# A change to a kernel

A Trainium2 kernel in raw Bass. Each change is traced through the code before it is run; then its result is given, and at the end why.

## The inputs

From the reference program:

~~~python
D_MODEL = 1024
BATCH = 1
SEQ = 256
DEPTH = 2
HEAD_DIM = 64
N_MIX_HEADS = D_MODEL // HEAD_DIM
A_Q_HEADS = N_MIX_HEADS // 2
A_KV_HEADS = 2
B_Q_HEADS = N_MIX_HEADS - A_Q_HEADS
B_KV_HEADS = 2
MIX_WIDTH = (A_Q_HEADS + B_Q_HEADS) * HEAD_DIM
QA_W = A_Q_HEADS * HEAD_DIM
KVA_W = A_KV_HEADS * HEAD_DIM
QB_W = B_Q_HEADS * HEAD_DIM
KVB_W = B_KV_HEADS * HEAD_DIM
IN_WIDTH = QA_W + 2 * KVA_W + QB_W + 2 * KVB_W
SPLITS = [QA_W, QA_W + KVA_W, QA_W + 2 * KVA_W, QA_W + 2 * KVA_W + QB_W,
          QA_W + 2 * KVA_W + QB_W + KVB_W]
BLOCK = 128
WINDOW = 128
GRID_W = 64
ROPE_THETA = 10000.0
ROPE_FREQS = HEAD_DIM // 4
PEER_HEADS = 8
PEER_NKEYS = 128
PEER_EXPERTS = PEER_NKEYS * PEER_NKEYS
PEER_DKEY = 256
PEER_TOPK = 16
PEER_CHUNK = 128
DEEPNORM_ALPHA = (2.0 * DEPTH) ** 0.25
DEEPNORM_BETA = (8.0 * DEPTH) ** -0.25
LN_EPS = 1e-5
RMS_EPS = 1e-6
NEG_INF = -1e30
DEPTH_2 = 1
CTX_LEN = 256
H_RET = 4
RET_DK = 128
RET_DV = 128
RET_W = H_RET * RET_DV
H_GDN = 4
def setup_inputs(seed=0):
    out = dict(first_inputs(seed))
    for name, value in second_inputs(seed + 1).items():
        if name != "x":
            out[name + "_2"] = value
    return out
def setup_inputs(seed=0):
    import zlib
    import numpy as np
    out = dict(_drawn_inputs(seed))
    spreads = {}
    factors = {'qn_g': 5.567,
     'kn_g': 4.302,
     'sink': 8.0,
     'gn_a_g': 3.649,
     'gn_b_g': 3.804,
     'norm_mix_post_2': 4.389,
     'norm_ffn_post_2': 6.248,
     'ret_gn_w_2': 5.081,
     'gdn_norm_w_2': 3.755}
    for name, (base, spread) in spreads.items():
        noise = np.random.default_rng([zlib.crc32(name.encode()), seed]).standard_normal(out[name].shape)
        drawn = base * np.exp(spread * noise) if base else spread * noise
        out[name] = jnp.asarray(drawn.astype(out[name].dtype))
    for name, factor in factors.items():
        out[name] = (out[name] * factor).astype(out[name].dtype)
    return out
~~~

## The kernel

This version passes the check below. Parts that the changes do not touch are left out, as marked.

~~~python
import concourse.bass as bass
from concourse import mybir
from contextlib import ExitStack
from itertools import chain
P = 128
ALU = mybir.AluOpType
ACT = mybir.ActivationFunctionType
F32 = mybir.dt.float32
U32 = mybir.dt.uint32
AX = mybir.AxisListType.X
T, D, NC_ = 256, 1024, 2
LAYERS = 2
NEXP = 16384
# ... lines 14 to 34 left out
        self.e, self.sem, self.at, self.n, self.seen = e, sem, at, 0, {}
    def wait_ge(self, sem, value):
        if value and self.seen.get(sem.num, 0) < value:
            self.seen[sem.num] = value
            self.e.wait_ge(sem, value)
    def done(self, ins, *names):
        ins.then_inc(self.sem, 1)
        self.n += 1
        self.tell(*names)
    def tell(self, *names):
        for name in names:
            self.at.put(name, self.sem, self.n)
class Vector(Engine):
    def tt(self, o, a, b, op, *names, chain=True):
        if chain:
            self.wait_ge(self.sem, self.n)
        self.done(self.e.tensor_tensor(o, a, b, op), *names)
    def ts(self, o, a, s1, s2, op0, op1, *names, chain=True):
        if chain:
            self.wait_ge(self.sem, self.n)
        if op1 is None:
            self.done(self.e.tensor_scalar(o, a, s1, None, op0), *names)
        else:
            self.done(self.e.tensor_scalar(o, a, s1, s2, op0, op1), *names)
    def stt(self, o, a, s, b, op0, op1, *names, chain=True):
        if chain:
            self.wait_ge(self.sem, self.n)
        self.done(self.e.scalar_tensor_tensor(out=o, in0=a, scalar=s, in1=b, op0=op0, op1=op1), *names)
# ... lines 63 to 65 left out
    def cp(self, o, a, *names):
        self.wait_ge(self.sem, self.n)
        self.done(self.e.tensor_copy(o, a), *names)
    def fill(self, o, x, *names):
        self.wait_ge(self.sem, self.n)
        self.done(self.e.memset(o, x), *names)
# ... lines 72 to 76 left out
        self.done(self.e.max(out=o, in_=a), *names)
# ... lines 78 to 83 left out
        self.done(self.e.match_replace(out=o, in_to_replace=m, in_values=a, imm_value=x), *names)
class Scalar(Engine):
    def act(self, o, a, f, *names, chain=True, **k):
        if chain:
            self.wait_ge(self.sem, self.n)
        self.done(self.e.activation(o, a, f, **k), *names)
    def cp(self, o, a, *names):
        self.act(o, a, ACT.Copy, *names)
class Gpsimd(Engine):
    def tt(self, o, a, b, op, *names):
        self.wait_ge(self.sem, self.n)
        self.done(self.e.tensor_tensor(o, a, b, op), *names)
# ... lines 96 to 99 left out
        self.held, self.turn = [None] * 8, list(range(8))
# ... lines 101 to 107 left out
    def mm(self, o, lhsT, rhs, start=True, stop=True):
        return self.e.matmul(o, lhsT, rhs, start=start, stop=stop, skip_group_check=True)
    def tr(self, o, src, ident):
        return self.e.transpose(o, src, ident)
def bc(a, axis, n):
    u = a.unsqueeze(axis)
    s = list(u.shape)
    s[axis] = n
    return u.to_broadcast(s)
def heads(a, n):
    return a.rearrange("p (h x) -> p h x", h=n)
# ... lines 119 to 126 left out
def run(*gens):
    for _ in together(*gens):
        pass
# ... lines 130 to 156 stand in the diff
            return ar(o[name], 1024 * n).rearrange(form, **k)
        self.x, self.tag, self.ar, self.t = x, "x" if x else "ctx", ar, t
        self.row_blocks, self.conv_blocks, self.conv_blocks2 = rows, convs, convs2
        self.Rk, self.Rv = (v(n, 1, "p (c n) -> p c n", c=2) for n in ("Rk", "Rv"))
# ... lines 161 to 180 left out
        two = lambda o, n: ar(o, n).rearrange("p (c n) -> p c n", c=2)
# ... lines 182 to 200 left out
def build(nc, d, out):
    import numpy as np
    ctx = ExitStack()
    with ctx:
        def sb(name, n, dt=F32):
            return ctx.enter_context(nc.sbuf_tensor(name, [P, n], dt))
        def sem(name):
            return ctx.enter_context(nc.semaphore(name))
# ... lines 209 to 212 left out
        gath_sems = [sem(f"gather{i}_landed") for i in range(GATHERS)]
        expert_sems = [[[sem(f"expert{w}_{i}_{x}_loaded") for x in ("up", "down")] for i in range(EXPERT_BUFFERS)]
                       for w in range(2)]
        xg_sems = [[sem(f"rows{w}_{i}_landed") for i in range(4)] for w in range(2)]
# ... lines 217 to 223 left out
        ring = sb("ring", RING * 1024)
        arena = sb("arena", ARENA)
        cst = sb("cst", CONST_COLS)
# ... lines 227 to 233 stand in the diff
        def tile_of(*name):
            return banks[where.get(name, 0)]
# ... lines 236 to 240 left out
        ident = C("ident")
# ... lines 242 to 247 left out
        def ar(o, n):
            assert o + n <= ARENA
            return arena[:, o:o + n]
        def R(i, k):
            return ring[:, i * 1024:(i + k) * 1024]
        smalls = {n: sm(d[n].shape[1]) for n in ("qn_g", "kn_g", "sink", "a_log", "dt_bias", "ret_decay",
                                                  "b_mod", "cvec", "conv", "norm_cols")}
# ... lines 255 to 263 left out
        modT, cmT = sm(48), sm(16)
        gsx, gsc, gs2 = sm(8), sm(8), sm(8)
        t16, cs = sm(16), sm(16)
        csv = cs.rearrange("p (k s) -> p k s", k=8)
        nm = smalls["norm_cols"]
        rd = smalls["ret_decay"]
        at = Counts()
        S4 = ar(20480, 2048).rearrange("p (s n) -> p s n", s=4)
        ctx_side = Side(False, ar, {"Rk": 9600, "Rv": 10624, "GG": 11648, "GkT": 13696}, 16768,
                        [("Rk", 0, 0), ("Rv", 1, 16)], [(0, "Gk", 0, 4), (1, "Gv", 16, 8)])
        ctx_rows = ar(11648, 2048).rearrange("p (c n) -> p c n", c=2)
        hcT = ar(14720, 2048).rearrange("p (k t) -> p k t", k=8)
# ... lines 276 to 289 stand in the diff
                      [(1, "Gv", 8, 8)])
        moe_side = MoeSide(ar, modT, iu)
# ... lines 292 to 294 left out
        def BG(i):
            return R(0 if i % 2 == 0 else 16, 4)
        def tensor_program(pe):
            def fresh(*name, among=range(8)):
                b, old = pe.bank(*name, among=among)
                if old:
                    pe.wait_ge(*at("out", *old))
                return b
# ... lines 303 to 339 left out
            def attention(l):
# ... lines 341 to 375 left out
                def softmax(br, c, lane):
# ... lines 377 to 395 left out
                    for i0 in range(0, 16, 4):
                        pe.wait_ge(*at("out", "pT", l, br, c, i0))
# ... lines 398 to 422 left out
            def peer(l, background):
# ... lines 424 to 431 left out
                def queries(i, c):
                    b = fresh("q", l, i, c)
                    pe.wait_ge(*at("loaded", "wq", l, i))
# ... lines 435 to 443 left out
                def scores(c, hf):
                    for j in (2 * hf, 2 * hf + 1):
                        b = fresh("s", l, c, j)
                        pe.wait_ge(*at("loaded", "keys", l))
                        pe.wait_ge(*at("out", "q", l, j, c))
                        for m in range(4):
                            hp = 4 * j + m
# ... lines 451 to 510 stand in the diff
                                       among=among)
                if not s.x:
# ... lines 513 to 522 left out
            def conv_features(s, xT, kinds, at_, among, *ready):
# ... lines 524 to 549 left out
            def gdn_chunk(s, dr, c, TT, among):
# ... lines 551 to 561 left out
                for cc in range(2):
                    pe.wait_ge(*at("out", s.tag, "Gk", "T", cc, 0))
# ... lines 564 to 644 left out
            def context_states():
                s = ctx_side
                def lane(dr):
                    TT, kd = ctx_lanes[dr]
                    for c in ((0, 1) if dr == 0 else (1, 0)):
                        yield from gdn_chunk(s, dr, c, TT, LATE)
                        yield from ret_chunk(s, dr, c, kd, None, LATE)
                return together(lane(0), lane(1))
# ... lines 653 to 706 left out
            def moe():
# ... lines 708 to 776 left out
                def experts(wave, steps, first_load, more):
                    def turn(s):
                        for k0 in (0, 4):
                            b = fresh("xT", wave, s, k0, among=rest)
                            pe.wait_ge(*at("rows", wave, s))
                            turn4(b, lambda k: m.xg[s % 4][:, k * P:(k + 1) * P], k0, "xT", wave, s, k0)
# ... lines 783 to 828 left out
                for x in range(2):
                    pe.wait_ge(*at("first wave", x))
                over = pe.e.value_load(flag[0:1, 0:1], min_val=0, max_val=1)
                first, seen = pe.n, dict(pe.seen)
# ... lines 833 to 835 left out
                with pe.e.Else():
                    pe.e.sem_inc(pe.sem, pe.n - first)
                pe.seen = seen
                add_gated("ffn", ar(12544, 1024))
# ... lines 840 to 849 stand in the diff
                v.wait_ge(*at("ps", *name))
                v.cp(o, tile_of(*name)[:, :], ("out", *name))
# ... lines 852 to 868 left out
            def turned_affine(dst, tag, s1, s2):
                for c in range(2):
                    yield
                    v.wait_ge(*at("ps", *tag, c, 0))
                    for j in range(4):
# ... lines 874 to 893 stand in the diff
                proj = ar(0, 3072).rearrange("p (c n) -> p c n", c=2)
# ... lines 895 to 935 left out
                def softmax(br, c, lane):
# ... lines 937 to 945 left out
                    for k in range(4):
                        yield
                        if br == 1:
                            v.wait_ge(*at("ps", "sc", l, br, c, k))
                            x = S[:, k * 512:(k + 1) * 512]
                            v.stt(x, tile_of("sc", l, br, c, k)[:, :], 0.125, x, ALU.mult, ALU.add,
                                  ("out", "sc", l, br, c, k))
                    if br == 0:
                        v.wait_ge(*at("out", "sc", l, br, c, 3))
# ... lines 955 to 969 left out
                    v.wait_ge(*at("ps", "pv", l, br, c))
                    v.tt(heads(mix[:, c, br * 512:(br + 1) * 512], 8), heads(tile_of("pv", l, br, c)[:, :], 8),
                         bc(den, 2, 64), ALU.mult, ("out", "pv", l, br, c))
# ... lines 973 to 995 left out
            def topk(groups, n, vals, ids, src, alt):
                for i in range(groups):
                    x, y = src[:, i * n:(i + 1) * n], alt[:, i * n:(i + 1) * n]
                    a, b = vals[:, i * 16:i * 16 + 8], vals[:, i * 16 + 8:i * 16 + 16]
                    v.max8(a, x)
                    v.index8(ids[:, i * 16:i * 16 + 8], a, x)
# ... lines 1002 to 1007 stand in the diff
                tv, f1, f2, x1, x2 = (ar(8480 + 64 * i, 64) for i in range(5))
                ii, pos, pu = iu[:, 0:128], iu[:, 128:192], iu[:, 192:256]
                s8 = asm["s8"]
                s = 2 * l + 1
                take_kt(hT, ("hT", s), 0, 0)
                def route(q):
                    c, hf = UNITS[q]
# ... lines 1015 to 1106 stand in the diff
                col = C("col")
                v.ts(dcol[:, 0:1], col, -1.0, 127.0, ALU.mult, ALU.add)
# ... lines 1109 to 1198 left out
            def gdn_chunk(s, dr, c, TT, smalls3):
# ... lines 1200 to 1265 left out
                if s.x:
                    O = s.Ogdn[:, c, :]
# ... lines 1268 to 1271 left out
                v.tt(S, S, tile_of(*g, "S")[:, :], ALU.add, ("out", *g, "S"))
            def ret_chunk(s, dr, c, kd, qe, Dret):
# ... lines 1274 to 1276 left out
                if s.x:
# ... lines 1278 to 1280 left out
                    O = s.Oret[:, c, :]
# ... lines 1282 to 1296 left out
                v.tt(S, S, tile_of(*g, "S")[:, :], ALU.add, ("out", *g, "S"))
# ... lines 1298 to 1308 left out
            def context_states():
                s = ctx_side
                def lane(dr):
                    TT, kd = ctx_lanes[dr]
                    for c in ((0, 1) if dr == 0 else (1, 0)):
                        yield from gdn_chunk(s, dr, c, TT, gsm[dr])
                        yield from ret_chunk(s, dr, c, kd, None, None)
                yield from together(lane(0), lane(1))
                v.tell(("used", "ctx lanes"))
# ... lines 1318 to 1416 left out
            def moe():
# ... lines 1418 to 1525 left out
                    def turn(s):
                        v.wait_ge(*at("ps", "xT", wave, s, 0))
                        if s >= 2:
                            v.wait_ge(*at("ps", "up", wave, s - 2))
                        for j in range(4):
                            v.ts(m.XT[s % 2][:, j * P:(j + 1) * P], tile_of("xT", wave, s, 0)[:, j * P:(j + 1) * P],
                                 gs2[:, j:j + 1], m.sh2[:, j:j + 1], ALU.mult, ALU.add, ("out", "xT", wave, s, 0), chain=False)
# ... lines 1533 to 1569 left out
                for x in range(2):
                    v.wait_ge(*at("first wave", x))
# ... lines 1572 to 1578 left out
                with v.e.Else():
                    v.e.sem_inc(v.sem, v.n - first)
# ... lines 1581 to 1592 left out
            v.tell(("used", "ln0"))
            decays()
# ... lines 1595 to 1604 stand in the diff
                a.wait_ge(*at("ps", *name))
                a.cp(o, tile_of(*name)[:, :], ("out", *name))
# ... lines 1607 to 1630 left out
            def squares(s, c, scratch):
                a.wait_ge(*at("cent", s, c))
                a.act(scratch, h[:, c, :], ACT.Square, ("sq", s, c), accum_out=st["ss"][:, c:c + 1])
# ... lines 1634 to 1638 left out
            def attention(l):
# ... lines 1640 to 1650 left out
                def softmax(br, c, lane):
                    S = ar(8192 + 2048 * lane, 2048)
                    mx, den, snk = (ar(19712 + 24 * lane + 8 * i, 8) for i in range(3))
                    for k in range(4):
                        yield
                        if br == 0:
                            a.wait_ge(*at("ps", "sc", l, br, c, k))
                            a.act(S[:, k * 512:(k + 1) * 512], tile_of("sc", l, br, c, k)[:, :], ACT.Copy,
                                  ("out", "sc", l, br, c, k), scale=0.125)
# ... lines 1660 to 1676 left out
            def peer(l, background):
# ... lines 1678 to 1683 left out
                def scores(c, hf):
                    for j in (2 * hf, 2 * hf + 1):
                        take(SC[:, (4 * c + j) * 512:(4 * c + j + 1) * 512], "s", l, c, j)
                def exp_of(q):
# ... lines 1688 to 1693 stand in the diff
                        queries(2 * hf, c)
# ... lines 1695 to 1719 stand in the diff
                a.act(sc8["ea"], smalls["a_log"], ACT.Exp)
                a.act(cd, rd, ACT.Exp, scale=128.0)
                a.wait_ge(*at("decay"))
                a.act(dec, dec, ACT.Exp, ("decays",))
            def row_features(s):
                for name, _, _ in s.row_blocks:
# ... lines 1726 to 1728 left out
                    for c in range(2):
                        a.wait_ge(*at("ps", s.tag, name, c))
                        a.act(X[:, c, :], tile_of(s.tag, name, c)[:, :], ACT.Copy, ("out", s.tag, name, c),
                              scale=P ** -0.5 if name == "Rk" else 1.0)
# ... lines 1733 to 1748 left out
            def conv_features(s, kinds, at_):
# ... lines 1750 to 1752 left out
                for kind, name, area, f0 in kinds:
                    for _ in range(3):
                        yield
                    for m0 in (0, 2):
                        if last:
                            a.wait_ge(*at("silu", s.tag, last))
# ... lines 1759 to 1826 left out
            def context_states():
                s = ctx_side
                def lane(dr):
                    TT, kd = ctx_lanes[dr]
                    for c in ((0, 1) if dr == 0 else (1, 0)):
                        yield from gdn_chunk(s, dr, c, TT, gsm[dr])
                        yield from ret_chunk(s, dr, c, None)
                return together(lane(0), lane(1))
# ... lines 1835 to 1887 left out
            def moe():
# ... lines 1889 to 1935 left out
                for x in range(2):
                    a.wait_ge(*at("first wave", x))
                over = a.e.value_load(flag[0:1, 0:1], min_val=0, max_val=1)
                first, seen = a.n, dict(a.seen)
                with a.e.If(over > 0):
                    experts(1, AGAIN, 48)
                with a.e.Else():
                    a.e.sem_inc(a.sem, a.n - first)
                a.seen = seen
                for c in range(2):
                    a.wait_ge(*at("y sum", c))
                add_gated("ffn", m.sums[0], ar(12544, 2048).rearrange("p (c n) -> p c n", c=2))
            for c in range(2):
                squares(0, c, ar(0, 1024))
            decays()
# ... lines 1951 to 1960 stand in the diff
            def rsqrt(x, after, *name):
                g.wait_ge(*at(*after))
                g.tt(x, x, mhalf[:, 0:x.shape[-1]], ALU.pow, name)
            def attention(l):
# ... lines 1965 to 1981 left out
                for c in range(2):
# ... lines 1983 to 2008 stand in the diff
            counts = [0] * GATHERS
# ... lines 2010 to 2066 left out
            def context_states():
                s = ctx_side
                def lane(dr):
                    for c in ((0, 1) if dr == 0 else (1, 0)):
                        yield from gdn_chunk(s, dr, c, ctx_lanes[dr][0])
                        yield
                return together(lane(0), lane(1))
# ... lines 2074 to 2089 left out
            def moe():
# ... lines 2091 to 2094 left out
                def experts(wave, steps, at_):
                    index = lambda table, s: bass.IndirectOffsetOnAxis(ap=table[:, at_ + s:at_ + s + 1], axis=0)
                    def fetch(s):
# ... lines 2098 to 2104 left out
                        at.put(("rows", wave, s), xg_sems[wave][s % 4], 16 * (s // 4 + 1))
# ... lines 2106 to 2130 left out
                for x in range(2):
                    g.wait_ge(*at("first wave", x))
# ... lines 2133 to 2137 left out
                rsqrt(st["rs"][:, 0:2], ("ffn", "var"), "ffn", "rstd")
            rsqrt(st["rs"][:, 0:2], ("var", 0, 0), "rstd", 0, 0)
# ... lines 2140 to 2149 stand in the diff
                for name in after:
                    sp.wait_ge(*at(*name))
# ... lines 2152 to 2155 left out
            def block(i, k, src, *names, after=(), sems=ring_sems):
                load(R(i, k)[:, 0:src.shape[-1]], src, sems[i], *names, after=after)
            def row(i, r, *names, after=()):
# ... lines 2159 to 2161 left out
            def modulate(blocks, before):
                for i in blocks:
                    block(0 if i % 2 == 0 else 16, 4, d["w_mod"][i], ("loaded", "w_mod", i),
                          after=[("used", "w_mod", i - 2) if i - blocks[0] > 1 else before[i % 2]])
            def ctx_block(i, name, before):
                block(0 if i % 2 == 0 else 16, 4, d["w_in2"][i], ("loaded", "ctx", name), after=[before])
# ... lines 2168 to 2172 left out
            for name in ("b_mod", "cvec", "conv", "norm_cols"):
                load(smalls[name], d[name], s_in, ("inputs",))
# ... lines 2175 to 2181 stand in the diff
                block(12, 4, d["w_o"][l, 0], ("loaded", "w_o", l, 0),
                      after=[*last, ("used", "ln2", 0)] if l else ())
                block(16, 4, d["w_o"][l, 1], ("loaded", "w_o", l, 1),
                      after=[("used", "ctx lanes")] if l else [("used", "ln0")])
# ... lines 2186 to 2197 left out
                before = [("used", "wq", l, 3), ("used", "wq", l, 2)]
                if l == 0:
                    load(ctx_rows, rows_of(d["ctx"]), s_ctx, ("loaded", "ctx"), after=[("out", "s", 0, 1, 3)])
# ... lines 2201 to 2214 stand in the diff
            row(18, 13, ("loaded", "mix", "post"), after=[("used", "x", "Rq")])
            row(17, 12, ("loaded", "nw"))
            for i, b in enumerate((5, 7, 8, 9, 10, 11)):
                block(13, 4, d["w_in2"][b], ("loaded", "gate", i),
                      after=[("used", "gate", i - 1)] if i else [("used", "x", "Rv"), ("used", "x", "Rq")])
# ... lines 2220 to 2231 left out
            load(rows_of(y_tab), ar(6400, 4096).rearrange("p (c n) -> p c n", c=4), s_tab, ("tables",),
                 after=[("rows zero",)])
# ... lines 2234 to 2247 left out
            for x in range(2):
                sp.wait_ge(*at("first wave", x))
# ... lines 2250 to 2268 left out
        at.known = True
        block = ctx.enter_context(nc.Block())
# ... lines 2271 to 2301 left out
    pos = np.stack([np.arange(T) // 64, np.arange(T) % 64], -1).astype(f)
# ... lines 2303 to 2320 left out
    at, o = {}, 0
    for k, v in t.items():
        at[k] = (o, v.shape[1])
        o += v.shape[1]
    return at, o, np.ascontiguousarray(np.concatenate([v.astype(f) for v in t.values()], 1))
# ... lines 2326 to 2335 left out
def arrays_of(i):
# ... lines 2337 to 2339 left out
    rows = [a["ln_in_g"], a["ln_in_b"]]
# ... lines 2341 to 2356 left out
    r["norm_cols"] = np.concatenate([cols(a["norm_mix_pre_2"][0]), cols(a["norm_ffn_pre_2"][0])], 1)
    r["w_in"] = tiles(a["w_in"])
# ... lines 2359 to 2366 stand in the diff
    r["w_in2"] = tiles(np.concatenate([w[:, 0:2048], w[:, 2064:]], 1))
    r["w_gab"] = tiles(w[:, 2048:2064], 16)[0]
# ... lines 2369 to 2388 left out
    for name, rows in TABLES.items():
# ... lines 2390 to 2393 left out
~~~

## The check

Each version is built for the chip and then run in the instruction-level simulator with its race detector on. The run must end, and the outputs must be finite and agree with the reference within bounds. A version can fail by a data race, a semaphore race, a deadlock, NaN or inf, wrong values, a read of memory that it has not written, or a refusal by the build. The simulator fills memory that was never written with NaN and refuses most reads of bytes that still belong to an earlier tile. The race detector takes semaphore waits and drains, with what follows from them, as order. Queue order serves between TensorE's matmuls and transposes, except in the row-tile case below; on another engine it does not order a compute instruction's write after an earlier compute instruction's read, whatever the distance. It also counts as data races, when nothing orders them, two engines on one PSUM bank and 32-partition quadrant, reads included; two matmuls from different row tiles of one tiling mode into one bank and quadrant; and two Pool instructions in which different Q7 cores both read or both write the same 16 partitions, the cores being counted from each operand's start partition. A wait on an engine's compute instruction covers its earlier compute instructions. Most reads of SBUF or PSUM bytes last written under another tensor's name are refused, padding included.

## Change 1, to the kernel above

~~~diff
--- before.py
+++ after.py
@@ -130,27 +130,19 @@
 def advance(phases, n):
     for _ in range(n):
         next(phases)
-GATHERS = 10
-SUMS, TURNS, OTHERS, LATE = ((0, 1), (2, 3)), (4,), (5, 6, 7), (5, 6, 7, 0, 1)
+GATHERS = 6
+SUMS, OTHERS, LATE = ((0, 1), (2, 3)), (4, 5, 6, 7), (4, 5, 6, 7, 0, 1)
 WQ_AT = (4, 8, 16, 0)
 UNITS = [(0, 0), (0, 1), (1, 0), (1, 1)]
-BESIDE_U = [[20, 20, 0, 0], [10, 10, 0, 0]]
-BESIDE_V = [[14, 17, 14, 24], [0, 1, 0, 0]]
-TURN_BATCH = 6
+ROUTE_PIECES, EXP_AT, WEIGHTS_AT = 24, 50, 54
+NORM_AT = (130, 131, 133, 137, 138)
+def beside(l, n):
+    if l:
+        return 1 if n in range(4, 104, 10) else 0
+    return 1 if n in range(4, 130, 3) or n in range(138, 252, 3) else 0
 def idle(n):
     for _ in range(n):
         yield
-def after_batch(l, q, b):
-    n, first = BESIDE_V[l][q], TURN_BATCH + 1
-    done = lambda x: n * max(0, x - first) // (16 - first)
-    return done(b + 1) - done(b)
-def after_gather(l, n):
-    r = sum(BESIDE_U[l][q] for q in range(4) if n == 128 * q + 32)
-    for q in range(4):
-        for b in range(16):
-            if n == min(128 * q + 64 + 4 * b + 9, 511):
-                r += after_batch(l, q, b)
-    return r
 class Side:
     def __init__(self, x, ar, o, t, rows, convs, convs2=()):
         def v(name, n, form, **k):
@@ -227,7 +219,6 @@
         small = sb("small", 1000)
         idx_u = sb("idx_u", 256, U32)
         iu = sb("iu", 512, U32)
-        idx_t = sb("idx_t", 256, U32)
         gab_sb = sb("gab", 128)
         banks = [ctx.enter_context(nc.psum_tensor(f"ps{i}", [P, 512], F32)) for i in range(8)]
         where = {}
@@ -276,14 +267,13 @@
         ctx_tiles = [R(i, 1)[:, 512 * j:512 * j + 512] for i in (0, 1, 2, 3, 16, 17, 18, 19) for j in range(2)]
         ctx_tiles += [ar(14720 + 512 * i, 512) for i in range(9)] + [ar(19328, 512), ar(19840, 512), ar(0, 512)]
         ctx_lanes = [(ctx_tiles[0:13], ctx_tiles[26]), (ctx_tiles[13:26], ctx_tiles[27])]
-        Z, SC = ar(6144, 2080), ar(0, 4096)
-        gs, aa, xd, wd = ar(9056, 256), ar(9312, 256), ar(8800, 128), ar(8928, 128)
-        def diagonal(half):
-            z = Z[64 * half:64 * half + 64, 16 * half:16 * half + 2064]
-            return z.rearrange("p (i x) -> p i x", x=129)[:, :, 0:128].rearrange("p i (j y) -> p i j y", y=32)[:, :, :, 0]
-        def by_slot(b, half):
-            x = b[64 * half:64 * half + 64, 0:128].rearrange("p (j h i) -> p h i j", j=4, h=2)
-            return x[:, half]
+        SC = ar(0, 4096)
+        gs, aa = ar(9056, 256), ar(9312, 256)
+        diagonals = [ar(8800, 128), ar(8928, 128)]
+        mod_rows = ar(18816, 512)
+        def landing(n):
+            i = n % GATHERS
+            return R(4 + 2 * i, 2) if i < 5 else ar(6144, 2048)
         x_side = Side(True, ar, {"Rk": 0, "Rv": 1024, "Rq": 2048, "RkT": 3072, "RqT": 4096, "GG": 5120, "GkT": 8192,
                                  "GqT": 9216, "Oret": 10240, "Ogdn": 11264}, 12288,
                       [("Rk", 0, 0), ("Rv", 1, 12), ("Rq", 4, 16)], [(0, "Gk", 4, 4), (2, "Gq", 0, 0)],
@@ -451,60 +441,48 @@
                             t = pe.mm(b[:, m * P:(m + 1) * P], qT[:, hp, c * P:(c + 1) * P], keys[:, hp * P:(hp + 1) * P])
                         pe.done(t, ("ps", "s", l, c, j))
                     pe.tell(("used", "keys", l))
-                def turn(x, name, q):
-                    b = fresh(name, l, q, among=TURNS)
-                    pe.wait_ge(*at(name, "rows", l, q))
-                    pe.done(pe.tr(b[:, 0:P], x, ident), ("ps", name, l, q))
-                def weighted_sums(q, i, two):
-                    c, hf = UNITS[q]
-                    n = 128 * q + 64 + 4 * i
-                    for j in range(4):
-                        pe.wait_ge(*at("landed", l, n + j))
-                    for k in range(2):
-                        for j in range(4):
-                            t = pe.mm(two[k][32 * j:32 * j + 32, :], Z[:, 32 * (4 * i + j):32 * (4 * i + j) + 32],
-                                      R(4 + (n + j) % GATHERS, 1)[:, k * 512:(k + 1) * 512],
-                                      hf == 0 and i == 0, hf == 1 and i == 15)
-                    pe.done(t, *[("used", "gather", l, n + j) for j in range(4)])
+                def weighted_sum(n, two):
+                    c, k = n // 128, n % 128
+                    pe.wait_ge(*at("diagonal", l, n))
+                    for x in range(2):
+                        t = pe.mm(two[x][:, :], diagonals[n % 2], landing(n)[:, D + 512 * x:D + 512 * x + 512],
+                                  k == 0, k == 127)
+                    pe.done(t, ("used", "gather", l, n))
+                    if k == 127:
+                        pe.tell(("ps", "acc", l, c, 0), ("ps", "acc", l, c, 1))
                 for c in range(2):
                     turned_rows(c)
                     for hf in range(2):
                         queries(2 * hf, c)
                         queries(2 * hf + 1, c)
                         scores(c, hf)
-                turn(xd, "idx", 0)
-                for q, (c, hf) in enumerate(UNITS):
-                    advance(background, BESIDE_U[l][q])
-                    if hf == 0:
-                        two = [fresh("acc", l, c, k, among=SUMS[c]) for k in range(2)]
-                    turn(wd, "weights", q)
-                    pe.wait_ge(*at("out", "weights", l, q))
-                    for i in range(16):
-                        weighted_sums(q, i, two)
-                        if i == TURN_BATCH and q < 3:
-                            turn(xd, "idx", q + 1)
-                        advance(background, after_batch(l, q, i))
-                    if hf:
-                        pe.tell(("ps", "acc", l, c, 0), ("ps", "acc", l, c, 1))
+                for n in range(256):
+                    if n % 128 == 0:
+                        two = [fresh("acc", l, n // 128, x, among=SUMS[n // 128]) for x in range(2)]
+                    weighted_sum(n, two)
+                    advance(background, beside(l, n))
                 for _ in background:
                     pass
             def modulation(i0, i1):
-                b = fresh("mod", i0, among=OTHERS)
+                def columns(i):
+                    b = fresh("mod columns", i, among=OTHERS)
+                    pe.wait_ge(*at("out", "mod", i))
+                    for m in range(4):
+                        t = pe.mm(b[:, 2 * m:2 * m + 2], mod_rows[0:2, m * P:(m + 1) * P], ident[0:2, 0:2])
+                    pe.done(t, ("ps", "mod columns", i))
                 for i in range(i0, i1):
-                    yield
+                    if i > i0:
+                        columns(i - 1)
+                    b = fresh("mod", i, among=OTHERS)
                     pe.wait_ge(*at("loaded", "w_mod", i))
                     pe.wait_ge(*at("silu"))
-                    w = BG(i)
-                    for m in range(4):
-                        j = 4 * (i - i0) + m
-                        for k in range(8):
-                            t = pe.mm(b[:, 2 * j:2 * j + 2], w[:, k * 512 + m * P:k * 512 + (m + 1) * P],
-                                      csv[:, k, :], k == 0, k == 7)
-                        if m < 3:
-                            yield
-                    pe.done(t, ("used", "w_mod", i))
-                    yield
-                pe.tell(("ps", "mod", i0))
+                    for k in range(8):
+                        t = pe.mm(b[0:2, :], csv[:, k, :], BG(i)[:, k * 512:(k + 1) * 512], k == 0, k == 7)
+                    pe.done(t, ("ps", "mod", i), ("used", "w_mod", i))
+                    yield
+                columns(i1 - 1)
+                yield
+                yield
             def row_features(s, xT, among, *ready):
                 for name, i, area in s.row_blocks:
                     yield from rows_mm((s.tag, name), xT, R(area, 4), 512, ("loaded", s.tag, name), *ready,
@@ -840,10 +818,11 @@
             for l in range(LAYERS):
                 attention(l)
                 if l == 0:
-                    peer(l, chain(modulation(0, 4), context_rows(), modulation(4, 8),
-                                  conv_features(ctx_side, hcT, ctx_side.conv_blocks, 0, OTHERS), context_states()))
+                    peer(l, chain(modulation(0, 4), context_rows(),
+                                  conv_features(ctx_side, hcT, ctx_side.conv_blocks, 0, OTHERS), idle(5),
+                                  context_states()))
                 else:
-                    peer(l, chain(modulation(8, 12), idle(1)))
+                    peer(l, modulation(4, 12))
             second()
         def vector_program(v):
             def take(o, *name):
@@ -874,20 +853,28 @@
                         v.ts(dst[:, j, c * P:(c + 1) * P], tile_of(*tag, c, 0)[:, j * P:(j + 1) * P],
                              s1[:, j:j + 1], s2[:, j:j + 1], ALU.mult, ALU.add, ("out", *tag, c, 0))
             def layer_norm(s, chunks, g, b, names):
+                for _ in layer_norm_parts(s, chunks, g, b, names):
+                    pass
+            def layer_norm_parts(s, chunks, g, b, names):
                 sums, q, r = st["sum"], st["ss"], st["rs"]
                 for c in chunks:
                     v.red(sums[:, c:c + 1], h[:, c, :])
+                yield
                 for c in chunks:
                     v.ts(sums[:, c:c + 1], sums[:, c:c + 1], -1.0 / D, None, ALU.mult, None)
                     v.ts(h[:, c, :], h[:, c, :], sums[:, c:c + 1], None, ALU.add, None, ("cent", s, c))
+                yield
                 part = slice(chunks[0], chunks[-1] + 1)
                 for c in chunks:
                     v.wait_ge(*at("sq", s, c))
                 v.ts(r[:, part], q[:, part], 1.0 / D, 1e-5, ALU.mult, ALU.add, ("var", s, chunks[0]))
+                yield
                 v.wait_ge(*at("rstd", s, chunks[0]))
                 for c in chunks:
                     v.wait_ge(*at("loaded", *names[0]))
                     v.stt(h[:, c, :], h[:, c, :], r[:, c:c + 1], g, ALU.mult, ALU.mult)
+                yield
+                for c in chunks:
                     v.wait_ge(*at("loaded", *names[1]))
                     v.tt(h[:, c, :], h[:, c, :], b, ALU.add, ("h", s, c))
             def attention(l):
@@ -1002,6 +989,7 @@
                     v.replace8(y, a, x, -3e38, chain=False)
                     v.max8(b, y)
                     v.index8(ids[:, i * 16 + 8:i * 16 + 16], b, y)
+                    yield
             def peer(l, background):
                 SC2, OH = ar(4096, 1024), ar(5120, 1024)
                 vv, iif = ar(8224, 128), ar(8352, 128)
@@ -1015,92 +1003,93 @@
                     sc = SC[:, 1024 * q:1024 * q + 1024]
                     for j in (2 * hf, 2 * hf + 1):
                         v.wait_ge(*at("out", "s", l, c, j))
-                    topk(8, P, vv, ii, sc, SC2)
+                    yield from topk(8, P, vv, ii, sc, SC2)
                     v.cp(iif, ii)
                     v4 = vv.rearrange("p (h s k) -> p h s k", h=4, s=2)
                     i4 = iif.rearrange("p (h s k) -> p h s k", h=4, s=2)
                     cand = sc.rearrange("p (h a b) -> p h a b", h=4, a=16)
                     v.tt(cand, bc(v4[:, :, 0, :], 3, 16), bc(v4[:, :, 1, :], 2, 16), ALU.add)
-                    topk(4, 256, tv, pos, sc, SC2)
+                    yield
+                    yield from topk(4, 256, tv, pos, sc, SC2)
                     v.ts(pu, pos, 4, None, ALU.logical_shift_right, None)
                     v.cp(f1, pu)
                     v.ts(pu, pos, 15, None, ALU.bitwise_and, None)
                     v.cp(f2, pu)
+                    g, t3 = gs[:, 64 * q:64 * q + 64], heads(tv, 4)
+                    v.tt(heads(g, 4), t3, t3[:, :, 0:1].to_broadcast([P, 4, 16]), ALU.subtract, ("g", l, q))
+                    yield
                     o3 = OH.rearrange("p (s k) -> p s k", k=16)
                     o4 = OH.rearrange("p (h s k) -> p h s k", h=4, s=16)
                     for side, pf, ee in ((0, f1, x1), (1, f2, x2)):
                         v.tt(o3, bc(C("iota16"), 1, 64), bc(pf, 2, 16), ALU.is_equal)
+                        yield
                         v.tt(o4, o4, bc(i4[:, :, side, :], 2, 16), ALU.mult)
+                        yield
                         v.red(ee, o3)
+                        yield
                     v.stt(x1, x1, 128.0, x2, ALU.mult, ALU.add)
-                    if q:
-                        v.wait_ge(*at("ps", "idx", l, q - 1))
-                    v.ts(xd[:, 0:64], x1, float(l * NEXP), None, ALU.add, None)
-                    v.cp(idx_u[:, 64 * q:64 * q + 64], xd[:, 0:64], ("idx", l, q))
-                    v.cp(xd[:, 64:128], xd[:, 0:64], ("idx", "rows", l, q))
-                    g, t3 = gs[:, 64 * q:64 * q + 64], heads(tv, 4)
-                    v.tt(heads(g, 4), t3, t3[:, :, 0:1].to_broadcast([P, 4, 16]), ALU.subtract, ("g", l, q))
-                def turned_index(q):
-                    v.wait_ge(*at("ps", "idx", l, q))
-                    for half in range(2):
-                        o = idx_t[64 * half:64 * half + 64, 64 * q:64 * q + 64].rearrange("p (i j) -> p i j", j=4)
-                        v.cp(o, by_slot(tile_of("idx", l, q), half), ("out", "idx", l, q))
-                def dots(q, k):
-                    n, c = 128 * q + k, UNITS[q][0]
-                    row = R(4 + n % GATHERS, 1)
-                    v.wait_ge(*at("landed", l, n))
-                    v.wait_ge(v.sem, v.n)
-                    v.done(v.e.tensor_tensor_reduce(
-                        out=row, in0=row, in1=h[:, c, :], scale=1.0, scalar=0.0, op0=ALU.mult, op1=ALU.add,
-                        accum_out=aa[:, 64 * q + k:64 * q + k + 1]), ("used", "gather", l, n), ("dots", l, q))
+                    v.ts(x1, x1, float(l * NEXP), None, ALU.add, None)
+                    v.cp(idx_u[:, 64 * q:64 * q + 64], x1, ("idx", l, q))
+                    yield
                 def weights(q):
                     g = gs[:, 64 * q:64 * q + 64]
                     v.wait_ge(*at("exp g", l, q))
                     v.red(s8[:, 0:4], heads(g, 4))
                     v.recip(s8[:, 0:4], s8[:, 0:4])
-                    v.tt(heads(g, 4), heads(g, 4), bc(s8[:, 0:4], 2, 16), ALU.mult)
-                    v.wait_ge(*at("gelu", l, q))
-                    v.tt(wd[:, 64:128], wd[:, 0:64], g, ALU.mult)
-                    v.tt(wd[:, 0:64], wd[:, 0:64], g, ALU.mult, ("weights", "rows", l, q))
+                    v.tt(heads(g, 4), heads(g, 4), bc(s8[:, 0:4], 2, 16), ALU.mult, ("weights", l, q))
+                def dots(n):
+                    row = landing(n)[:, 0:D]
+                    v.wait_ge(*at("landed", l, n))
+                    v.wait_ge(v.sem, v.n)
+                    v.done(v.e.tensor_tensor_reduce(
+                        out=row, in0=row, in1=h[:, n // 128, :], scale=1.0, scalar=0.0, op0=ALU.mult, op1=ALU.add,
+                        accum_out=aa[:, n:n + 1]), ("dots", l, n))
                 def finish(c):
                     for i in range(2):
                         x = h[:, c, i * 512:(i + 1) * 512]
                         v.wait_ge(*at("ps", "acc", l, c, i))
                         v.stt(x, x, ALPHA, tile_of("acc", l, c, i)[:, :], ALU.mult, ALU.add, ("out", "acc", l, c, i))
-                    layer_norm(2 * l + 2, (c,), R(14, 1), R(15, 1), (("ln2", l, 0), ("ln2", l, 1)))
-                v.fill(Z, 0.0, ("zero", l))
-                route(0)
+                    yield from layer_norm_parts(2 * l + 2, (c,), R(14, 1), R(15, 1), (("ln2", l, 0), ("ln2", l, 1)))
+                    yield
+                for _ in route(0):
+                    pass
                 take_kt(hT, ("hT", s), 1, 4)
-                for q, (c, hf) in enumerate(UNITS):
-                    for k in range(64):
-                        dots(q, k)
-                        if (q, k) == (0, 24):
-                            turned_index(0)
-                    advance(background, BESIDE_U[l][q])
-                    weights(q)
-                    if q == 2:
-                        finish(0)
+                weights(0)
+                first = finish(0)
+                for n in range(256):
+                    dots(n)
+                    q, k = n // 64, n % 64
                     if q < 3:
-                        route(q + 1)
-                        turned_index(q + 1)
-                    advance(background, BESIDE_V[l][q])
+                        if k == 1:
+                            pieces = route(q + 1)
+                        if k in range(2, 2 + 2 * ROUTE_PIECES, 2):
+                            next(pieces, None)
+                        if k == WEIGHTS_AT:
+                            weights(q + 1)
+                    if n in NORM_AT:
+                        next(first)
+                    advance(background, beside(l, n))
                 for _ in background:
                     pass
-                finish(1)
+                for _ in finish(1):
+                    pass
                 v.tell(("used", "ln2", l))
             def modulation(i0, i1):
-                for _ in range(5 * (i1 - i0)):
-                    yield
-                v.wait_ge(*at("ps", "mod", i0))
-                n = 4 * (i1 - i0)
-                pv = tile_of("mod", i0)[:, 0:2 * n].rearrange("p (j s) -> p j s", s=2)
-                v.tt(modT[:, 4 * i0:4 * i1], pv[:, :, 0], smalls["b_mod"][:, 4 * i0:4 * i1], ALU.add, ("out", "mod", i0))
-                if i0 == 0:
-                    v.tt(cmT, pv[:, :, 1], smalls["b_mod"][:, 0:16], ALU.add, ("out", "mod", i0))
-                    v.stt(gsx, modT[:, 8:16], 1.0, nm[:, 0:8], ALU.add, ALU.mult)
-                    v.stt(gsc, cmT[:, 8:16], 1.0, nm[:, 0:8], ALU.add, ALU.mult, ("gsc",))
-                if i1 == 12:
-                    v.stt(gs2, modT[:, 32:40], 1.0, nm[:, 8:16], ALU.add, ALU.mult, ("gs2",))
+                yield
+                yield
+                for i in range(i0, i1):
+                    v.wait_ge(*at("ps", "mod columns", i))
+                    pv = tile_of("mod columns", i)[:, 0:8].rearrange("p (j s) -> p j s", s=2)
+                    part = slice(4 * i, 4 * i + 4)
+                    v.tt(modT[:, part], pv[:, :, 0], smalls["b_mod"][:, part], ALU.add, ("out", "mod columns", i))
+                    if i < 4:
+                        v.tt(cmT[:, part], pv[:, :, 1], smalls["b_mod"][:, part], ALU.add, ("out", "mod columns", i))
+                    if i == 3:
+                        v.stt(gsx, modT[:, 8:16], 1.0, nm[:, 0:8], ALU.add, ALU.mult)
+                        v.stt(gsc, cmT[:, 8:16], 1.0, nm[:, 0:8], ALU.add, ALU.mult, ("gsc",))
+                    if i == 11:
+                        v.stt(gs2, modT[:, 32:40], 1.0, nm[:, 8:16], ALU.add, ALU.mult, ("gs2",))
+                    yield
             def decays():
                 v.wait_ge(*at("sigmoid c"))
                 v.tt(cs, smalls["cvec"], t16, ALU.mult, ("silu",))
@@ -1595,10 +1584,10 @@
             for l in range(LAYERS):
                 attention(l)
                 if l == 0:
-                    peer(l, chain(modulation(0, 4), context_rows(), modulation(4, 8),
-                                  conv_features(ctx_side, ctx_side.conv_blocks, 0, ""), context_states()))
+                    peer(l, chain(modulation(0, 4), context_rows(),
+                                  conv_features(ctx_side, ctx_side.conv_blocks, 0, ""), idle(5), context_states()))
                 else:
-                    peer(l, chain(modulation(8, 12), idle(1)))
+                    peer(l, modulation(4, 12))
             second()
         def scalar_program(a):
             def take(o, *name):
@@ -1688,6 +1677,15 @@
                     g = gs[:, 64 * q:64 * q + 64]
                     a.wait_ge(*at("g", l, q))
                     a.act(g, g, ACT.Exp, ("exp g", l, q))
+                def weigh(n):
+                    w = aa[:, n:n + 1]
+                    a.wait_ge(*at("dots", l, n))
+                    a.act(w, w, ACT.Gelu)
+                    a.wait_ge(*at("weights", l, n // 64))
+                    a.act(w, w, ACT.Copy, scale=gs[:, n:n + 1])
+                    if n > 1:
+                        a.wait_ge(*at("used", "gather", l, n - 2))
+                    a.act(diagonals[n % 2], ident, ACT.Copy, ("diagonal", l, n), scale=w)
                 for c in range(2):
                     take_kt(hT, ("hT", s), c, 4 - 4 * c)
                     for hf in range(2):
@@ -1695,25 +1693,25 @@
                         queries(2 * hf + 1, c)
                         scores(c, hf)
                 exp_of(0)
-                for q, (c, hf) in enumerate(UNITS):
-                    advance(background, BESIDE_U[l][q])
-                    if q:
-                        a.wait_ge(*at("ps", "weights", l, q - 1))
-                        a.wait_ge(*at("used", "gather", l, 128 * q - 1))
-                    a.wait_ge(*at("dots", l, q))
-                    a.act(wd[:, 0:64], aa[:, 64 * q:64 * q + 64], ACT.Gelu, ("gelu", l, q))
-                    a.wait_ge(*at("zero", l))
-                    a.wait_ge(*at("ps", "weights", l, q))
-                    for half in range(2):
-                        a.cp(diagonal(half), by_slot(tile_of("weights", l, q), half), ("out", "weights", l, q))
-                    if q == 2:
+                for n in range(256):
+                    weigh(n)
+                    if n == NORM_AT[1]:
                         squares(2 * l + 2, 0, ar(4096, 1024))
-                    if q < 3:
-                        exp_of(q + 1)
-                    advance(background, BESIDE_V[l][q])
+                    if n % 64 == EXP_AT and n < 192:
+                        exp_of(n // 64 + 1)
+                    advance(background, beside(l, n))
                 for _ in background:
                     pass
                 squares(2 * l + 2, 1, ar(4096, 1024))
+            def modulation(i0, i1):
+                yield
+                for i in range(i0, i1):
+                    a.wait_ge(*at("ps", "mod", i))
+                    if i > i0:
+                        a.wait_ge(*at("ps", "mod columns", i - 1))
+                    a.cp(mod_rows[0:2, :], tile_of("mod", i)[0:2, :], ("out", "mod", i))
+                    yield
+                yield
             def decays():
                 a.wait_ge(*at("inputs"))
                 a.act(t16, smalls["cvec"], ACT.Sigmoid, ("sigmoid c",))
@@ -1951,10 +1949,10 @@
             for l in range(LAYERS):
                 attention(l)
                 if l == 0:
-                    peer(l, chain(idle(20), context_rows(), idle(20),
-                                  conv_features(ctx_side, ctx_side.conv_blocks, 0), context_states()))
+                    peer(l, chain(modulation(0, 4), context_rows(),
+                                  conv_features(ctx_side, ctx_side.conv_blocks, 0), idle(5), context_states()))
                 else:
-                    peer(l, idle(21))
+                    peer(l, modulation(4, 12))
             second()
         def gpsimd_program(g):
             mhalf = C("mhalf")
@@ -1983,26 +1981,24 @@
                     rsqrt(st["rs"][:, c:c + 1], ("var", 2 * l + 1, c), "rstd", 2 * l + 1, c)
             def peer(l, background):
                 def gather(n):
-                    q, k = n // 128, n % 64
-                    of_v = n // 64 % 2
                     i = n % GATHERS
-                    idx = idx_t if of_v else idx_u
-                    g.wait_ge(*at("out", "idx", l, q) if of_v else at("idx", l, q))
+                    g.wait_ge(*at("idx", l, n // 64))
                     if n >= GATHERS:
                         g.wait_ge(*at("used", "gather", l, n - GATHERS))
                     else:
-                        g.wait_ge(*at("used", "wq", l, i // 4) if i < 8 else at("used", "keys", l))
+                        g.wait_ge(*at("used", "wq", l, i // 2) if i < 4 else at("used", "keys", l))
                     g.e.indirect_dma_start(
-                        out=R(4 + i, 1), out_offset=None, in_=d["peer_v" if of_v else "peer_u"],
-                        in_offset=bass.IndirectOffsetOnAxis(ap=idx[:, 64 * q + k:64 * q + k + 1], axis=0)
-                    ).then_inc(gath_sems[i], 16)
+                        out=landing(n), out_offset=None, in_=d["peer_uv"],
+                        in_offset=bass.IndirectOffsetOnAxis(ap=idx_u[:, n:n + 1], axis=0)).then_inc(gath_sems[i], 16)
                     counts[i] += 16
                     at.put(("landed", l, n), gath_sems[i], counts[i])
-                for n in range(512):
-                    gather(n)
-                    if n == 320 + 9:
+                for n in range(256 + 5):
+                    if n < 256:
+                        gather(n)
+                    if n == NORM_AT[2] + 5:
                         rsqrt(st["rs"][:, 0:1], ("var", 2 * l + 2, 0), "rstd", 2 * l + 2, 0)
-                    advance(background, after_gather(l, n))
+                    if n >= 5:
+                        advance(background, beside(l, n - 5))
                 for _ in background:
                     pass
                 rsqrt(st["rs"][:, 1:2], ("var", 2 * l + 2, 1), "rstd", 2 * l + 2, 1)
@@ -2140,10 +2136,10 @@
             for l in range(LAYERS):
                 attention(l)
                 if l == 0:
-                    peer(l, chain(idle(20), context_rows(), idle(20),
-                                  conv_features(ctx_side, ctx_side.conv_blocks, ""), context_states()))
+                    peer(l, chain(idle(6), context_rows(), conv_features(ctx_side, ctx_side.conv_blocks, ""), idle(5),
+                                  context_states()))
                 else:
-                    peer(l, idle(21))
+                    peer(l, idle(10))
             second()
         def sync_program(sp):
             def load(o, src, sem, *names, after=()):
@@ -2175,7 +2171,7 @@
             row(16, 0, ("loaded", "ln0", 0))
             row(17, 1, ("loaded", "ln0", 1))
             for l in range(LAYERS):
-                last = [("used", "gather", 0, n) for n in range(502, 512)] if l else []
+                last = [("used", "gather", 0, 255)] if l else []
                 block(0, 4, d["w_in"][l, 0], ("loaded", "w_in", l, 0), after=[("used", "ctx lanes")] if l else ())
                 block(4, 4, d["w_in"][l, 1], ("loaded", "w_in", l, 1), after=last)
                 block(8, 4, d["w_in"][l, 2], ("loaded", "w_in", l, 2), after=last)
@@ -2201,14 +2197,13 @@
                     modulate(range(0, 4), before)
                     ctx_block(0, "Rk", ("used", "w_mod", 2))
                     ctx_block(1, "Rv", ("used", "w_mod", 3))
-                    modulate(range(4, 8), [("used", "ctx", "Rk"), ("used", "ctx", "Rv")])
-                    ctx_block(2, "Gk", ("used", "w_mod", 6))
-                    ctx_block(3, "Gv", ("used", "w_mod", 7))
+                    ctx_block(2, "Gk", ("used", "ctx", "Rk"))
+                    ctx_block(3, "Gv", ("used", "ctx", "Rv"))
                 else:
-                    modulate(range(8, 12), before)
+                    modulate(range(4, 12), before)
             block(0, 4, d["w_in2"][0], ("loaded", "x", "Rk"), after=[("used", "w_mod", 10)])
             block(16, 4, d["w_in2"][4], ("loaded", "x", "Rq"), after=[("used", "w_mod", 11)])
-            block(4, 4, d["w_in2"][2], ("loaded", "x", "Gk"), after=[("used", "gather", 1, n) for n in range(502, 512)])
+            block(4, 4, d["w_in2"][2], ("loaded", "x", "Gk"), after=[("used", "gather", 1, 255)])
             block(8, 4, d["w_in2"][3], ("loaded", "x", "Gv"), after=[])
             block(12, 4, d["w_in2"][1], ("loaded", "x", "Rv"), after=[("used", "ln2", 1)])
             block(0, 4, d["w_in2"][6], ("loaded", "x", "Gq"), after=[("used", "x", "Rk")])
@@ -2359,8 +2354,7 @@
     r["w_o"] = tiles(a["w_o"])
     r["peer_wq"] = tiles(a["peer_wq"])
     r["peer_keys"] = a["peer_keys"].transpose(0, 4, 1, 2, 3).reshape(LAYERS, P, 2048)
-    r["peer_u"] = a["peer_u"].reshape(-1, D)
-    r["peer_v"] = a["peer_v"].reshape(-1, D)
+    r["peer_uv"] = np.concatenate([a["peer_u"].reshape(-1, D), a["peer_v"].reshape(-1, D)], 1)
     r["ctx"] = a["ctx_2"][0]
     r["w_mod"] = tiles(a["w_mod_2"][0])
     w = a["w_in_2"][0]
~~~

### Trace

1. Hunks in order.
- Constants: `GATHERS` 10→6, `TURNS` gone, bank 4 joins `OTHERS` and `LATE`; new `beside`, `NORM_AT`, `EXP_AT`, `WEIGHTS_AT`.
- `idx_t` dropped.
- Arena: `Z`, `xd`, `wd` dropped; `diagonals` at 8800 and 8928; `mod_rows` at 18816..19328; `landing` gives `R(4+2i,2)` or `ar(6144,2048)`.
- TensorE `peer`: two matmuls per gather; `modulation` writes `b[0:2,:]`, then `columns`.
- TensorE chains: `modulation(4,12)` moves to layer 1, `idle(5)` added.
- VectorE: layer norm, `topk` and `route` become generators; new `dots(n)`, `weights`, `modulation`.
- VectorE chains as on TensorE.
- ScalarE: `weigh(n)`, new `modulation`, chains.
- GpSimd: 256 gathers from `peer_uv`, background five trips late, `idle(6)`/`idle(10)`.
- Sync: `last` is gather 255; `w_mod` and ctx block order.
- Host: `peer_uv` of width 2048.

2. Landing slots. Slots 0..4 are ring 4-5, 6-7, 8-9, 10-11, 12-13, the same ring 4..13 as before; `R(14)`, `R(15)` stay free for ln2. Slots 0,1 lie in ring 4..7 and wait `("used","wq",l,0)`; slots 2,3 wait wq 1, matching `WQ_AT` (4, 8). Slot 4 waits `("used","keys",l)`. Slot 5 is arena 6144..8192, inside old `Z` (6144..8224), between `OH` (ends 6144) and `vv` (8224). It waits `("idx",l,0)`, a VectorE instruction at the point where the old `v.fill(Z)` stood, plus the keys tell on TensorE. Closed by those two waits.

3. Slot reuse. `dots(n)` writes `landing(n)[:,0:D]`; the matmul reads `[:,D:2D]`. Gather n+6 waits `("used","gather",l,n)`, the matmul, which waited `diagonal` n, which followed `("dots",l,n)`, which waited `landed`. Both halves are covered. Each slot has its own semaphore with one DMA in flight, counted 16 per use.

4. `weigh`. Each `a.act` chains on ScalarE's own semaphore, so Gelu, the `gs` scale and the diagonal are ordered. `diagonals[n % 2]` is rewritten after `("used","gather",l,n-2)`. For n=0,1 of layer 1, the order runs through `finish(1)` of layer 0 on VectorE. Copy with a [P,1] scale operand: the Trainium skill, ScalarE: Activation LUTs, gives scale as an immediate or per-partition pointer; it does not say whether the builder allows this for Copy. Values: diag(w)ᵀ·V gives token p the row w[p]·V[p], accumulated over k=0..127, `start` at k==0 in one bank per half. Correct form.

5. Route timing. The pieces number 8+1+4+1+6+1 = 21 yields, below 24 calls at k=2..48. The 13th call ends the second `topk`; the 14th (k=28) tells `g`; the 21st (k=42) tells `idx`. Gather 64(q+1) is needed at `dots` k=64. `exp_of` follows `weigh` at k=50, `weights` runs at k=54, and ScalarE needs it at k=64. No cycle; the `weigh` wait on `weights` closes the `gs` read.

6. `finish(0)`. Five `next` calls: n=130 reads both acc banks after the tell at k==127 and sums; 131 centres; 133 waits `sq` from ScalarE at n=131; 137 waits `rstd`; 138 adds `b` and stops at the fourth... count: `layer_norm_parts` has 4 yields, `finish` one more, so 5 calls land exactly. GpSimd runs `rsqrt` after gather 138, which needs `used` 132, hence `dots(132)`, before VectorE's `var` at 133. `dots(134..137)` have gathers issued before it. The `squares` scratch `ar(4096,1024)` is `SC2`, which `route(3)` writes from n=130 (k=2) on.

7. Is that scratch shared in time? `route(3)`: `pieces` made at n=129, first `next` at n=130 runs `topk` group 0: `v.replace8(y,...)` into `alt[:,0:128]` = arena 4096..4224, then `max8(b,y)`, `index8(...,y)`. Group 1 runs at n=132 (4224..4352), group 2 at n=134. ScalarE at n=131: `squares(2l+2,0,ar(4096,1024))` waits `("cent",s,0)` and writes all of 4096..5120.
- Against group 0: `cent` is told at n=131 on VectorE, after group 0. Ordered.
- Against group 1 at n=132: VectorE's order is `dots(132)`, `next(pieces)`. `dots(132)` waits `landed` 132, whose gather waited `used` 126, that is ScalarE's `diagonal` 126, earlier than `squares`. The wait on `sq` comes at n=133, after group 1.
- From the other side, `squares` waits only for `cent` (n=131), and ScalarE's previous waits are `dots` 131 and `used` 129. None covers VectorE at n=132.

8. Background between them? For l=0, `beside(0,n)`: `range(4,130,3)` ends at 127, the second range starts at 138, so n=130..137 advance nothing. No background wait on ScalarE can intervene, and any earlier one names an instruction before `squares`. In the passing code `finish(0)` ran whole, waiting `sq`, before `route(3)`, which kept the two apart; the interleave removes that. So ScalarE's Square write to 4224..4352 and VectorE's `match_replace` write and `max`/`index` reads of the same bytes have no order between them. `replace8` has `chain=False`, and the chained waits are on VectorE's own semaphore only. This is a data race in layer 0, on every schedule.

9. Modulation. TensorE yields n+2 times (6 for 0..4, 10 for 4..12), VectorE 2+n, ScalarE 1+n+1, GpSimd 6 and 10: equal. `beside(1,n)` gives 10 steps. `mod_rows` is written by ScalarE after `("ps","mod columns",i-1)` and read after `("out","mod",i)`. It overlaps `ctx_tiles` at 14720+8·512 = 18816, used in `context_states` later; layer 1's first write follows layer 0's end. The `columns` matmul has K=2, four `start` writes into disjoint columns of one bank without accumulation. It runs in a different tiling from the 128-row ones, in its own bank. At i<4 the second `out` tell overrides the first on the same engine.

10. Background count, l=0: 42 + 38 = 80 steps. The yields of `context_rows`, `conv_features` and `context_states` are left out, so neither a shortfall in `advance` nor the alignment across engines can be checked. Old total 40+69 = 109 with 40 modulation steps gives about 69 others; new 6+69+5 = 80, which agrees with 80. The first 42 steps then cover modulation, rows, conv and the idle; `LATE` banks 0,1 are taken through `fresh` after `finish(0)` frees them at n=130.

11. Sync. A wait on the matmul of gather 255 covers TensorE's earlier ones. `ctx_block(2)` reuses ring 0..3 after `("used","ctx","Rk")`, block 3 ring 16..19 after Rv. `modulate(range(4,12))` at i=4,5 uses `before`, later i-2. In order.

12. Weighing. The one fault followed to the end is step 7-8: `squares` and `route(3)`'s `topk` share `ar(4096,1024)` unordered at n=131/132 of layer 0. A refusal of Copy with a pointer scale, or a deadlock in the unseen background code of the first 42 steps, would come earlier but is unsupported by the printed lines. The forecast is a data race.

Verdict before the run: it fails with a data race (chance of passing: 6 in 100).

### Result

The version failed with a data race.

~~~text
RaceCondition: Single-core race (core 0)
WRITE(arena) without proper synchronization with prior op WRITE(arena) which is Activation instruction #520, but this WRITE is only synchronized with Activation instructions through #507.
Prior Instruction I-6200 : ACT Activation wait:S[act_done]>=519 out=[dt.float32@arena_set+4096:[[22528, 128], [1, 1024]], dt.float32@small_set+524:[[1000, 128], [1, 1]]] in=[dt.float32@h_set:[[2048, 128], [1, 1024]], 0, 1, 0] func=ActivationFunctionType.Square  update:S[act_done]++1
Current Instruction I-12226 : DVE MatchReplace out=[dt.float32@arena_set+4224:[[22528, 128], [1, 128]]] in=[dt.float32@arena_set+8240:[[22528, 128], [1, 8]], dt.float32@arena_set+3200:[[22528, 128], [1, 128]]] imm_value=-3e+38  update:S[dve_done]++1
~~~

## Trying a fix

Steps 7 and 8 found it: Activation #520 is `squares` at 4096..5120, while the DVE MatchReplace at 4224, reading 3200, is group 1 of `route(3)`, ordered only through #507. VectorE needs `sq` before n=132, so its wait moves ahead of the second `yield`.

~~~diff
--- before.py
+++ after.py
@@ -864,8 +864,8 @@
                     v.ts(sums[:, c:c + 1], sums[:, c:c + 1], -1.0 / D, None, ALU.mult, None)
                     v.ts(h[:, c, :], h[:, c, :], sums[:, c:c + 1], None, ALU.add, None, ("cent", s, c))
-                yield
                 part = slice(chunks[0], chunks[-1] + 1)
                 for c in chunks:
                     v.wait_ge(*at("sq", s, c))
+                yield
                 v.ts(r[:, part], q[:, part], 1.0 / D, 1e-5, ALU.mult, ALU.add, ("var", s, chunks[0]))
                 yield
~~~

VectorE now waits for Square at n=131, before group 1 at n=132; group 0 stays ordered by `cent`. ScalarE reaches `squares` after `weigh(131)`, which needs only `dots(131)` and matmul 129, so no cycle forms. Five `next` calls still meet five yields. The other `squares` follows the whole of `route(3)`. The main risk is a second fault in the rearranged background after n=138, whose lines are largely left out. Chance of passing: 72 in 100.

The patched version passed the check.

The run confirms the patch in the simulator; it was not run on a chip. It cures the fault: Square ends before group 1 starts. It gives up Square's overlap with `dots(132)`, group 1 and `dots(133)`, and keeps the rest of the change. The other `squares` needs no mending.

## Why change 1 failed

The rule is the check's: order between two engines comes only from semaphore waits and drains, with what follows from them. Before the change, `finish(0)` ran whole, `sq` wait included, ahead of `route(3)`.

A chip could be harmed (not run): the Trainium skill (Trainium Architecture — The Big Picture) calls unsynchronized access by two engines to the same memory a real hazard. Squares landing in `y` between `replace8` and `max8(b, y)` could change the chosen experts.

The trace in hindsight. The forecast before the first run was right, by the real cause. Step 7 decided it, and step 8 named what had protected these lines before. One detail of step 2 is false: `("idx", l, 0)` is told at the end of `route(0)`, while the old `v.fill(Z)` stood before `route(0)`; the wait names a later instruction, so the step's conclusion stands. Step 7 followed the order only to `diagonal` 126; the wait of `finish(0)` on the `acc` banks at n=130 reaches `diagonal` 127, which fits the message (twelve instructions of `weigh` 128..131 between #507 and #520) and still precedes `squares`. The counts recheck: 21 yields, the 14th call at k=28, the 21st at k=42, 42 + 38 = 80 against the old 109. Step 10 rested on left-out yields. The patched version keeps Copy with a pointer `scale` and the same background chains, so the doubts of steps 4, 10 and 12 are settled for the build and the simulator.

To carry over. When a change cuts sequential phases into generator pieces and interleaves them, list every scratch range those phases share and check each against the new order. Here the `sq` wait, standing before `route(3)` in VectorE's program, was all that kept `route(3)`'s use of that range after ScalarE's write to it.
